# A change to a kernel

A Trainium2 kernel in raw Bass. Each change is traced through the code before it is run; then its result is given, and at the end why.

## The inputs

From the reference program:

~~~python
D_MODEL = 2048
BATCH = 1
SEQ = 256
DEPTH = 2
MEM_TOKENS = 256
EPS = 1e-6
ROPE_THETA = 10000.0
Q_BLOCK = 128
MLA_HEADS = D_MODEL // 256
QK_NOPE_DIM = 128
QK_ROPE_DIM = 64
QK_HEAD_DIM = QK_NOPE_DIM + QK_ROPE_DIM
V_HEAD_DIM = 128
Q_LORA_RANK = D_MODEL // 4
KV_LORA_RANK = D_MODEL // 8
MLA_WIDTH = MLA_HEADS * V_HEAD_DIM
CONV_WIDTH = D_MODEL // 4
CONV_K = 3
MEM_HEADS = 4
MEM_HEAD_DIM = D_MODEL // 16
MEM_WIDTH = MEM_HEADS * MEM_HEAD_DIM
MIX_WIDTH = MLA_WIDTH + CONV_WIDTH + MEM_WIDTH
IN_SPLITS = (Q_LORA_RANK, KV_LORA_RANK, QK_ROPE_DIM, CONV_WIDTH, CONV_WIDTH, CONV_WIDTH, MEM_WIDTH, MIX_WIDTH)
IN_COLS = Q_LORA_RANK + KV_LORA_RANK + QK_ROPE_DIM + 3 * CONV_WIDTH + MEM_WIDTH + MIX_WIDTH
DEPTH_2 = 1
GRID_W = 64
CTX_LEN = 256
N_MIXERS = 3
N_MOD = 6
MLP_HIDDEN = 4 * D_MODEL
NORM_EPS = 1e-6
FNET_GROUPS = 8
FNET_GROUP_DIM = D_MODEL // FNET_GROUPS
HGRN_EXPAND = 128
HGRN_HEADS = D_MODEL // HGRN_EXPAND
HGRN_DK = HGRN_EXPAND
HGRN_CHUNK = 16
def setup_inputs(seed=0):
    out = dict(first_inputs(seed))
    for name, value in second_inputs(seed + 1).items():
        if name != "x":
            out[name + "_2"] = value
    return out
def setup_inputs(seed=0):
    import zlib
    import numpy as np
    out = dict(_drawn_inputs(seed))
    spreads = {}
    factors = {'q_norm_g': 8.0, 'kv_norm_g': 8.0, 'mem_norm_g': 8.0, 'b_mod_2': 6.4, 'norm_g_2': 4.31}
    for name, (base, spread) in spreads.items():
        noise = np.random.default_rng([zlib.crc32(name.encode()), seed]).standard_normal(out[name].shape)
        drawn = base * np.exp(spread * noise) if base else spread * noise
        out[name] = __import__('jax').numpy.asarray(drawn.astype(out[name].dtype))
    for name, factor in factors.items():
        out[name] = (out[name] * factor).astype(out[name].dtype)
    return out
~~~

## The kernel

This version passes the check below. Parts that the changes do not touch are left out, as marked.

~~~python
from contextlib import ExitStack
import concourse.bass as bass
from concourse import mybir
F32 = mybir.dt.float32
F32R = mybir.dt.float32r
I32 = mybir.dt.int32
BF16 = mybir.dt.bfloat16
ALU = mybir.AluOpType
ACT = mybir.ActivationFunctionType
AX_X = mybir.AxisListType.X
P = 128
D = 2048
SEQ = 256
MT = SEQ // P
KT = D // P
DEPTH = 2
HEADS, NOPE, ROPE, VD = 8, 128, 64, 128
QHEAD = NOPE + ROPE
QL, KVL = 512, 256
QLT, KVT = QL // P, KVL // P
CW = 512
CT = CW // P
MH = 4
EPS = 1e-6
NMOD = 6
MODCOLS = NMOD * D
C_Q = 0
C_KV = C_Q + QL
C_GB = C_KV + KVL + ROPE
C_GC = C_GB + CW
C_XIN = C_GC + CW
C_QM = C_XIN + CW
C_GATE = C_QM + MH * P
UNITW = 2048
RAW = 4
HIR = 4
AHEAD = 3
GROUPS = (
# ... lines 39 to 44 left out
NG = len(GROUPS)
UNIT_AT = [sum(g[3] for g in GROUPS[:i]) for i in range(NG + 1)]
LU = UNIT_AT[-1]
LH = 2 * LU
H_AT = [2 * u for u in UNIT_AT]
G_OF = {name: i for i, name in reversed(list(enumerate(g[0] for g in GROUPS)))}
ENDED = {H_AT[g + 1]: g for g in range(NG)}
MK_END = H_AT[1] - 2
assert LU % RAW == 0 and LH % HIR == 0 and NG % 2 == 1
FN_H = DEPTH * LH
ML_H = FN_H + 32
END_H = ML_H + 4 * 64
def acc_of(g):
    return (g + 1) % 2
def group_of(s):
    return max(g for g in range(NG) if H_AT[g] <= s)
ACT_READS = [g for g in range(NG) if GROUPS[g][1] != "FP"]
DVE_READS = [g for g in range(NG) if GROUPS[g][0] in ("mem", "uq", "wo") or GROUPS[g][1] == "FP"]
PAIRED = [g for g in range(NG) if GROUPS[g][1] == "FP"]
def act_reads(l, g):
    return l * len(ACT_READS) + sum(r <= g for r in ACT_READS)
def dve_reads(l, g):
    return l * len(DVE_READS) + sum(r <= g for r in DVE_READS)
ACT0, DVE0 = act_reads(DEPTH - 1, NG - 1), dve_reads(DEPTH - 1, NG - 1)
DVE1 = DVE0 + 4
BY_TOKEN = (FN_H - 8, ML_H - 8, END_H - 8)
def free_after(step):
    late = any(s + 4 <= step < s + 8 for s in BY_TOKEN)
    return step - (2 if late else 1) * HIR + 1
def stage_end(step):
    return min(s + 8 for s in BY_TOKEN if step < s + 8)
GATE_PART = (2, 0, 1, 3)
QK_AT = [59 + 3 * h for h in range(HEADS)] + [84 + 3 * h for h in range(MH)]
NH = HEADS + MH
WARM = 20
PT_LAG, PV_LAG = 4, 6
NORM_LAG, T_LAG, HI_LAG, KPE_LAG = 2, 4, 5, 6
C_CONV = 2 * KT + QLT + KVT
G_CONST = C_CONV + 3 * CT + 10
X_SQ_AT = ((6, 8), (2, 3))
X_N_AT = ((10, 11), (5, 6))
X_T_AT = (14, 9)
LAT_AT = (H_AT[G_OF["qlat"] + 1], H_AT[G_OF["kvlat"] + 1])
MSQ_AT = (2, 3, 10, 11)
MADD_AT = (3, 12, 13)
MSUM_AT, MROT_AT, MROW_AT, MSCALE_AT = 22, 24, 26, 30
MEM_AT = {f: (0, 1, 4, 5, 7, 9)[f // 2 - 2] for f in range(4, KT)}
MEM_HEAD = {f: LH - 10 + 2 * f for f in range(4)}
MOD_PASS = ((0, 4, 0), (2 * D, 2, 64), (3 * D, 4, 96), (5 * D, 2, 160))
MOD_UNITS = 192
MRING = 3
MOD_LEAD = 4
M3_BUSY = {q + PV_LAG for q in QK_AT}
HEAVY = ({21, 24, 26, 28, 30, 31, 32, 33, 39, 40, 41, 42, 44, 45, 46, 48, 49, 51, 52, 54, 55, 56, 63} | set(range(64, 69)) | {72, 77, 84, 91, 98, 119, 126, 133}
         | {e + i for e in (88, 96, 104, 112) for i in range(2)} | {120, 128, 136})
HEAVY_FIRST = {18}
def mod_slots():
    for l in range(DEPTH):
        for s in range(LH):
            if l == 0 and s in HEAVY_FIRST:
                continue
            if (18 <= s < 139 and s not in HEAVY or l and s in (3, 6, 7)) and l * LH + s < BY_TOKEN[0] - 3:
                yield l * LH + s
    for s in range(1, 22):
        if s % 8:
            yield FN_H + s
    for q in range(2):
        for s in range(64):
            if s % 8 in (2, 3, 5, 6) and (q or s > 8):
                yield ML_H + 64 * q + s
def may_sum(step):
    if step < FN_H:
        s = step % LH
        return 18 <= s < LH - 1 and s not in M3_BUSY and s - 1 not in M3_BUSY and step < BY_TOKEN[0] - 1
    if step < ML_H:
        return step < BY_TOKEN[1] - 1
    return 37 <= (step - ML_H) % 64 <= 44
MOD_LAST = [p[2] for p in MOD_PASS[1:]] + [MOD_UNITS]
def pass_of(j):
    return max(c for c, p in enumerate(MOD_PASS) if p[2] <= j)
def mod_plan():
    units, sums, free = {}, {}, -1
    for step in mod_slots():
        if len(units) == MOD_UNITS or step <= free:
            continue
        units[step] = len(units)
        if len(units) in MOD_LAST:
            free = step + 3
            while not may_sum(free):
                free += 1
            sums[free] = MOD_LAST.index(len(units))
    return units, sums
MOD_AT, MOD_SUM = mod_plan()
assert len(MOD_AT) == MOD_UNITS and len(MOD_SUM) == len(MOD_PASS)
MOD_END = {c: step for step, c in MOD_SUM.items()}
CV_AT = (4, 5, 9, 10)
ANG_AT = (6, 8, 12, 15)
GATE_ROW = (114, 116, 118, 121)
assert MOD_END[1] < LH + GATE_ROW[0] and MOD_END[2] < BY_TOKEN[1]
IDLE = 24
XN_PART = (slice(0, 512), slice(512, 1024), slice(1024, D))
LAST = (slice(0, D // 2), slice(D // 2, 3 * D // 4), slice(3 * D // 4, D))
PI = 3.1415925
INV_TURN = 0.15915494309189535
ROUNDER = 12582912.0
TURN_PARTS = (6.28125, 0.001934051513671875, 1.255422830581665e-06, 2.430840251310684e-10)
def half_of(step):
    if step >= FN_H:
        return 1024
    g = GROUPS[group_of(step % LH)]
    return g[2] * g[4] // 2
def build_program(nc, x, memt, positions, small, w_in, w_uq, w_ukv, w_mk, w_mv, w_o, post_g,
                  consts, rope_c, dft, cvec, bmod, ng2, w_mod, w_fnet, w_mlp_in, w_mlp_out, out):
    scratch = nc.dram_tensor("mod_rows", [2 * KT, P], F32).ap()
    ctx = ExitStack()
    with ctx:
        origin = nc.sbuf_base + (-nc.sbuf_base) % 64
        def at(name, shape, kb, dt=F32):
            return nc.alloc_sbuf_tensor_at(name, shape, dt, offset=origin + int(kb * 1024))
        def sem(name):
            return ctx.enter_context(nc.semaphore(name))
        H = at("H", [P, 2, KT, SEQ], 0, F32R)
        Y = at("Y", [P, 2, KT, SEQ], 32, F32R)
        Hhi, Hlo, Yhi, Ylo = H[:, 0], H[:, 1], Y[:, 0], Y[:, 1]
        raw = [at(f"raw{i}", [P, UNITW], 64 + 8 * i) for i in range(RAW)]
        wlo = [at(f"wlo{i}", [P, UNITW], 64 + 8 * i, F32R) for i in range(RAW)]
        whi = [at(f"whi{i}", [P, UNITW // 2], 96 + 4 * i, F32R) for i in range(HIR)]
        X = at("X", [P, MT, D], 112)
        A = 128
        qlh = at("qlh", [P, QLT, SEQ], A, F32R)
        qll = at("qll", [P, QLT, SEQ], A + 4, F32R)
        kvh = at("kvh", [P, KVT, SEQ], A + 8, F32R)
        kvl = at("kvl", [P, KVT, SEQ], A + 10, F32R)
        prob = at("prob", [P, 2, MT, SEQ], A)
        probT = at("probT", [P, MT, SEQ], A + 4)
        U = at("U", [P, CT, SEQ + 2], A + 6)
        gate = at("gate", [P, CT, SEQ], A + 6)
        junk = at("junk", [P, D], A, BF16)
        memr = at("memr", [P, 2, 4, SEQ], A + 4)
        rows = [at(f"rows{i}", [KT, P], A + 10 + i) for i in range(2)]
        O = at("O", [P, KT, SEQ], A + 12)
# ... lines 186 to 197 left out
        V = at("V", [P, MT, HEADS * VD], A + 42)
# ... lines 199 to 212 left out
        AB = at("AB", [P, KT, SEQ], 32)
# ... lines 214 to 235 left out
        R = at("R", [P, 2 * KT], m + 1.4375)
        A1 = at("A1", [P, KT], m + 1.5625)
        S1 = at("S1", [P, KT], m + 1.625)
        A2 = at("A2", [P, KT], m + 1.6875)
        cv = at("cv", [P, 3 * KT], m + 1.75)
        ropev = at("ropev", [P, 2], m + 1.9375)
        sc = at("sc", [P, 96], m + 1.96875)
        SS, MS, RS = 0, 4, 8
        LS, LM, LR = 12, 16, 20
        NM, RSUM, RINV = 24, 28, 32
        OM, OR = 46, 48
        POW, EPSC, MX = 50, 52, 54
        PS, PN, XP, XN = 64, 5, 80, 3
        cvx = at("cvx", [P, 96], m + 2.34375)
        assert origin + (m + 2.71875) * 1024 <= nc.sbuf_top
        banks = ctx.enter_context(nc.psum_tensor("banks", [P, 8, 512], F32))
        flat_banks = banks.rearrange("p b n -> p (b n)")
        acc = [flat_banks[:, 1024 * i:1024 * (i + 1)] for i in range(2)]
        M = [banks[:, 4 + i, :] for i in range(4)]
        pair = [flat_banks[:, 1024 * i:1024 * (i + 1)] for i in range(4)]
        MODCOL = 480
        def bank(g):
            return banks[:, g, :]
# ... lines 259 to 276 left out
        LN = ("ss", "rstd", "norm", "T", "hi", "lo")
# ... lines 278 to 284 left out
        mod_in = [sem(f"mod_in{i}") for i in range(MRING)]
        mod_used, mod_T, mod_out = map(sem, ("mod_used", "mod_T", "mod_out"))
        r_ready, r_T, rows_ready, rows_out = map(sem, ("r_ready", "r_T", "rows_ready", "rows_out"))
        row_in = [sem(f"row_in{i}") for i in range(2)]
        token_done, row_out, x_part = map(sem, ("token_done", "row_out", "x_part"))
        csx_ready, ab_ps, ab_out, ab_val, f_ps, f_pq, f_mix, f_hi, f_lo = map(sem, (
            "csx_ready", "ab_ps", "ab_out", "ab_val", "f_ps", "f_pq", "f_mix", "f_hi", "f_lo"))
        x2_xn, x2_T, x2_val, x2_hi, x2_lo = map(sem, ("x2_xn", "x2_T", "x2_val", "x2_hi", "x2_lo"))
        x_copied, x_sum, conv_in, conv_out = map(sem, ("x_copied", "x_sum", "conv_in", "conv_out"))
# ... lines 294 to 299 left out
        def flat(ap):
            return ap.rearrange("p h n -> p (h n)")
        def load_unit(sp, u, dst, src):
            if u >= RAW:
                sp.wait_ge(half_used, 2 * (u - RAW) + 2)
            sp.dma_start(dst, src).then_inc(raw_in[u % RAW], 16)
        def loaded(step):
            u = step // 2
            return (third_in, 16) if step == 4 else (raw_in[u % RAW], 16 * (u // RAW + 1))
        def tile_loaded(k):
            return (raw_in[0] if k == 3 else tile_in[k], 16)
        def first_part(sems, k):
            return (sems[1], k // 2 + 1) if k % 2 else (sems[0], k // 2 + 1)
        def weight_rows(w, k0, nk, c0, n):
            return w[k0 * P:(k0 + nk) * P, c0:c0 + n].rearrange("(k p) n -> p k n", p=P)
        def slot(u, nk, n):
            return raw[u % RAW][:, 0:nk * n].rearrange("p (k n) -> p k n", k=nk)
        def hi_part(step, n):
            for i, s in enumerate(BY_TOKEN):
                if s <= step < s + 4:
                    return early[i][:, step - s, 0:n]
            return whi[step % HIR][:, 0:n]
        def split_hi(act, step):
            u, n = step // 2, half_of(step)
            arrived, n_in = loaded(step)
            act.wait_ge(arrived, n_in)
            if step >= HIR:
                act.wait_ge(half_used, free_after(step))
            nc.scalar.activation(hi_part(step, n), raw[u % RAW][:, (step % 2) * n:(step % 2) * n + n],
                                 ACT.Copy).then_inc(hi_ready, 1)
        def split_lo(dve, step):
            u, n = step // 2, half_of(step)
            dve.wait_ge(hi_ready, step + 1)
            part = slice((step % 2) * n, (step % 2) * n + n)
            nc.vector.tensor_tensor(wlo[u % RAW][:, part], raw[u % RAW][:, part],
                                    hi_part(step, n).bitcast(F32), ALU.subtract).then_inc(lo_ready, 1)
        def mm(o, a, b, start, stop):
            return nc.tensor.matmul(o, a, b, start=start, stop=stop, skip_group_check=True)
        def halves(step, width, nk):
            n = nk * width
            hi = hi_part(step, n).rearrange("p (k n) -> p k n", n=width)
            lo = wlo[step // 2 % RAW][:, (step % 2) * n:(step % 2) * n + n].rearrange("p (k n) -> p k n", n=width)
            return hi, lo
        def fm_half(step, ps, act_in, cols, k0, nk, first, last, width, only=None):
            hi, lo = halves(step, width, nk)
            ah, al = act_in
            for kk in only or range(nk):
                k = k0 + kk
                for t, col in enumerate(cols):
                    o = ps[:, t * SEQ:(t + 1) * SEQ]
                    mm(o, col(hi[:, kk, :]), ah[:, k, :], first and kk == 0 and t % 2 == 0, False)
                    mm(o, col(hi[:, kk, :]), al[:, k, :], False, False)
                    w = mm(o, col(lo[:, kk, :]), ah[:, k, :], False, last and kk == nk - 1)
            return w
        def tm_half(step, ps, act_in, k0, nk, first, last, width, tokens=range(MT)):
            hi, lo = halves(step, width, nk)
            ah, al = act_in
            for kk in range(nk):
                k = k0 + kk
                for t in tokens:
                    o = ps[:, t * 512:t * 512 + width]
                    tok = slice(t * P, (t + 1) * P)
                    mm(o, ah[:, k, tok], hi[:, kk, :], first and kk == 0, False)
                    mm(o, ah[:, k, tok], lo[:, kk, :], False, False)
                    w = mm(o, al[:, k, tok], hi[:, kk, :], False, last and kk == nk - 1)
            return w
        def paired(l, g):
            return l * len(PAIRED) + PAIRED.index(g) + 1
        def pair_of(o, hi, lo, k, narrow_first, first, last):
            if narrow_first:
                mm(o[:, 0:SEQ], lo, Hhi[:, k, :], first, False)
                return mm(o, hi, H[:, :, k, :], False, last)
            mm(o, hi, H[:, :, k, :], first, False)
            return mm(o[:, 0:SEQ], lo, Hhi[:, k, :], False, last)
        def fp_half(step, ps, k0, nk, first, last):
            hi, lo = halves(step, 256, nk)
            for kk in range(nk):
                k = k0 + kk
                for t in range(2):
                    cols = slice(t * P, (t + 1) * P)
                    w = pair_of(ps[:, 512 * t:512 * t + 512], hi[:, kk, cols], lo[:, kk, cols], k, t % 2 == 1, first and kk == 0, last and kk == nk - 1)
            return w
        def pair_half(step, b0, k0, nk, first, last, only=None):
            hi, lo = halves(step, 512, nk)
            for kk in only or range(nk):
                k = k0 + kk
                for t in range(4):
                    cols = slice(t * P, (t + 1) * P)
                    w = pair_of(banks[:, b0 + t, :], hi[:, kk, cols], lo[:, kk, cols], k, t % 2 == 1, first and kk == 0, last and kk == nk - 1)
            return w
        def ukv_half(step, ps, k, first, last):
            hi, lo = halves(step, 512, 1)
            fm_half(step, ps, (kvh, kvl), [lambda w: w[:, 0:NOPE], lambda w: w[:, 256:256 + NOPE]], k, 1, first, last, 512)
            def vcols(w):
                return w[:, 0, :].rearrange("p (h c) -> p h c", h=2)[:, :, NOPE:NOPE + VD]
            for t in range(MT):
                o = ps[:, 512 + t * SEQ:512 + (t + 1) * SEQ].rearrange("p (h c) -> p h c", h=2)
                tok = slice(t * P, (t + 1) * P)
                mm(o, kvh[:, k, tok], vcols(hi), first and t == 0, False)
                mm(o, kvh[:, k, tok], vcols(lo), False, False)
                w = mm(o, kvl[:, k, tok], vcols(hi), False, last)
            return w
        def latent_tile(w, k):
            return M[2 * w + k // 2][:, k % 2 * SEQ:(k % 2 + 1) * SEQ]
        def x2_place(f):
            return bank(4 + f // 2 % 4)[:, f % 2 * SEQ:(f % 2 + 1) * SEQ]
        four = [lambda w, t=t: w[:, t * P:(t + 1) * P] for t in range(4)]
        def mem_tile(l, f):
            return memx[:, f, :] if l == 0 else memr[:, f // 4 % 2, f % 4, :]
        def mod(i):
            return modT[:, i * KT:(i + 1) * KT]
        def ng(i):
            return ngs[:, i * KT:(i + 1) * KT]
        block = ctx.enter_context(nc.Block())
        @block.sync
        def _(sp):
            mem_w = (w_mk, w_mv)
            def load_mods(step):
                for s in (step, step + 1):
                    if s in MOD_AT:
                        j = MOD_AT[s]
                        if j >= MRING:
                            sp.wait_ge(mod_used, j - MRING + 1)
                        col, groups, j0 = MOD_PASS[pass_of(j)]
                        n, k = P // groups, (j - j0) * (P // groups)
                        sp.dma_start(modw[j % MRING][:, :], w_mod[k:k + n, col:col + 1024 * groups].rearrange(
                            "n (e c) -> n e c", e=groups)).then_inc(mod_in[j % MRING], 16)
            def load_mem(b):
                sp.dma_start(memr[:, b % 2, :, :], memt[4 * b:4 * b + 4].rearrange("k p n -> p k n")).then_inc(memr_in[b % 2], 16)
            def load_memx(b):
                sp.dma_start(memx[:, 4 * b:4 * b + 4, :], memt[4 * b:4 * b + 4].rearrange("k p n -> p k n")).then_inc(mem_in[b], 16)
# ... lines 431 to 487 left out
            for i in range(4):
                u = FN_H // 2 + i
                load_unit(sp, u, slot(u, 4, 512), weight_rows(w_fnet, 4 * i, 4, 0, 512))
                load_mods(2 * u - MOD_LEAD)
            for n in range(1, 4):
                for i in range(4):
                    u = FN_H // 2 + 4 * n + i
                    load_unit(sp, u, slot(u, 4, 512), weight_rows(w_fnet, 4 * i, 4, 512 * n, 512))
                    load_mods(2 * u - MOD_LEAD)
            for q in range(4):
                for n in range(8):
                    for i in range(4):
                        u = ML_H // 2 + 32 * q + 4 * n + i
                        w = w_mlp_in[:, D * q:D * (q + 1)] if n < 4 else w_mlp_out[D * q:D * (q + 1), :]
                        load_unit(sp, u, slot(u, 4, 512), weight_rows(w, 4 * i, 4, 512 * (n % 4), 512))
# ... lines 503 to 517 left out
            def power(m0, r0, done, n=1):
                nc.gpsimd.tensor_tensor(sc[:, r0:r0 + n], sc[:, m0:m0 + n], sc[:, POW:POW + n], ALU.pow).then_inc(done, 1)
            def rstd(s0, m0, r0, done):
                nc.gpsimd.tensor_tensor(sc[:, m0:m0 + 2], sc[:, s0:s0 + 2], sc[:, EPSC:EPSC + 2], ALU.add).then_inc(pool_step, 1)
                pool.wait_ge(pool_step, next(n_rstd))
                power(m0, r0, done, 2)
# ... lines 524 to 543 left out
        def _(act):
            def square(t, n):
                nc.scalar.activation(junk[:, :], X[:, t, :], ACT.Square, scale=D ** -0.5,
                                     accum_out=sc[:, SS + 2 + t:SS + 3 + t]).then_inc(sq_step, 1)
                act.wait_ge(sq_step, n)
            def row_square(tile, n, t):
                q = junk[:, t * 512 + 1024 * (n % 2):(t + 1) * 512 + 1024 * (n % 2)]
                nc.scalar.activation(q, tile, ACT.Square, scale=D ** -0.5,
                                     accum_out=sc[:, PS + PN * t + n:PS + PN * t + n + 1]).then_inc(row_sq, 1)
            def row_squares(tiles, n):
                for t in range(MT):
                    row_square(tiles[t], n, t)
            def x_squares(stage, t):
                for c in range(2):
                    act.wait_ge(x_new, 2 + 4 * stage + 2 * t + c + 1)
                    nc.scalar.activation(junk[:, 1024 * c:1024 * (c + 1)], X[:, t, 1024 * c:1024 * (c + 1)], ACT.Square, scale=D ** -0.5,
                                         accum_out=sc[:, XP + XN * t + c:XP + XN * t + c + 1]).then_inc(x_part, 1)
                act.wait_ge(x_part, 4 * stage + 2 * t + 2)
            def token_end(stage, t):
                if t == 0:
                    act.wait_ge(token_done, stage + 1)
                else:
                    act.wait_ge(half_used, BY_TOKEN[stage] + 8)
            def round_mem(l, f):
                if l == 0:
                    act.wait_ge(mem_first[f] if f < 3 else mem_in[f // 4], 16)
                else:
                    act.wait_ge(memr_in[f // 4 % 2], 16 * (f // 8 + 1))
                if f >= 8:
                    act.wait_ge(half_used, l * LH + 4 * (f // 4 - 2) + 3 + f % 4 // 2)
                nc.scalar.activation(memh[:, f % 8, :], mem_tile(l, f), ACT.Copy,
                                     scale=gs[:, KT + f:KT + f + 1]).then_inc(mem_hi, 1)
# ... lines 576 to 591 left out
            def write_row(i):
                act.wait_ge(rows_ready, i + 1)
                act.dma_start(scratch[i * KT:(i + 1) * KT, :], rows[i][:, :]).then_inc(rows_out, 16)
            def spread_row(i):
                part = scratch[i * KT:(i + 1) * KT, :]
                act.wait_ge(rows_out, 16 * i + 16)
                act.dma_start(rowb[:, :], part.rearrange("k p -> (k p)").partition_broadcast(P)).then_inc(row_in[i], 16)
            def rotary_hi(l, i):
                act.wait_ge(rope_out, l * 5 + i + 1)
                if i == 0:
                    nc.scalar.activation(krh[:, :], kr[:, :], ACT.Copy).then_inc(rope_hi, 1)
                else:
                    nc.scalar.activation(qr[0:64, 2 * i - 2, :], qpe[0:64, i - 1, :], ACT.Copy)
                    nc.scalar.activation(qr[64:128, 2 * i - 1, :], qpe[64:128, i - 1, :], ACT.Copy).then_inc(rope_hi, 1)
            def ended(act, l, g):
                name = GROUPS[g][0]
                a = acc[acc_of(g)]
                i = g - G_OF[name]
                act.wait_ge(half_used, l * LH + H_AT[g + 1])
                if name == "mem":
                    for t in range(MT):
# ... lines 613 to 660 left out
            def latent_hi(l, w, nt):
                hi = (qlh, kvh)[w]
                for k in range(nt):
                    if k % 2 == 0:
                        act.wait_ge(lat[w]["T"], l * nt // 2 + k // 2 + 1)
                    r = (QLT if w else 0) + k
                    nc.scalar.activation(hi[:, k, :], latent_tile(w, k), ACT.Copy, scale=gs[:, 2 * KT + r:2 * KT + r + 1]).then_inc(lat[w]["hi"], 1)
            for l in range(DEPTH):
                base = l * LH
                for s in range(LH):
                    if base + s + AHEAD < stage_end(base + s):
                        split_hi(act, base + s + AHEAD)
# ... lines 673 to 750 left out
                    if s in ENDED:
                        ended(act, l, ENDED[s])
                    if l == DEPTH - 1 and s == GATE_ROW[2]:
                        act.wait_ge(r_T, 1)
                        nc.scalar.activation(rows[0][:, :], M[0][0:KT, 0:P], ACT.Copy).then_inc(rows_ready, 1)
                        write_row(0)
                    if l == DEPTH - 1 and s == GATE_ROW[3]:
                        spread_row(0)
                    for i in range(8):
# ... lines 760 to 780 left out
            for s in range(AHEAD):
                split_hi(act, FN_H + s)
            act.wait_ge(row_sq, 2 * 4 * DEPTH)
            act.sem_inc(acc_act, 1)
# ... lines 785 to 789 left out
            for g in range(KT // 2 + 2):
                if g < KT // 2:
                    act.wait_ge(f_ps, g + 1)
                    if g >= 2:
                        act.wait_ge(f_mix, g - 1)
                    nc.scalar.activation(flat(pq[:, g % 2, :, :]), bank(g), ACT.Copy).then_inc(f_pq, 1)
                if g >= 2:
                    act.wait_ge(f_mix, g - 1)
                    nc.scalar.activation(Hhi[:, 2 * g - 4:2 * g - 2, :], mix[:, g % 2, :, :], ACT.Copy).then_inc(f_hi, 1)
            for s in range(32):
                if FN_H + s + AHEAD < ML_H:
                    split_hi(act, FN_H + s + AHEAD)
                if s and s % 8 == 0:
                    n = s // 8 - 1
                    act.wait_ge(half_used, FN_H + s)
                    row_squares([acc[n % 2][:, t * 512:(t + 1) * 512] for t in range(MT)], n)
                    act.wait_ge(row_sq, 2 * (4 * DEPTH + n) + 2)
                    act.sem_inc(acc_act, 1)
            for t in range(MT):
# ... lines 809 to 811 left out
                if t == 0:
                    split_hi(act, ML_H)
                    split_hi(act, ML_H + 1)
            act.wait_ge(row_sq, 2 * 4 * (DEPTH + 1))
            act.sem_inc(acc_act, 1)
            def x2_value(p):
                act.wait_ge(x2_T, p)
                if p >= 2:
                    act.wait_ge(x2_lo, p - 1)
                for f in (2 * p, 2 * p + 1):
                    nc.scalar.activation(vtmp[:, f % 4, :], x2_place(f), ACT.Identity, scale=A2[:, f:f + 1],
                                         bias=modT[:, 3 * KT + f:3 * KT + f + 1]).then_inc(x2_val, 1)
            def x2_round(p):
                act.wait_ge(x2_val, 2 * p + 2)
                nc.scalar.activation(Hhi[:, 2 * p:2 * p + 2, :], vtmp[:, 2 * p % 4:2 * p % 4 + 2, :], ACT.Copy).then_inc(x2_hi, 1)
            for f, turned, rounded in ((0, x2_T0, x2_hi0), (1, x2_T1, x2_hi)):
                act.wait_ge(turned, 1)
                nc.scalar.activation(vtmp[:, f, :], x2_place(f), ACT.Identity, scale=A2[:, f:f + 1],
                                     bias=modT[:, 3 * KT + f:3 * KT + f + 1]).then_inc(x2_val, 1)
                act.wait_ge(x2_val, f + 1)
                nc.scalar.activation(Hhi[:, f, :], vtmp[:, f, :], ACT.Copy).then_inc(rounded, 1)
            for p in range(1, AHEAD):
                x2_value(p)
                if p == 1:
                    split_hi(act, ML_H + 2)
                x2_round(p)
            def whole_squares(j):
                act.wait_ge(acc_dve, DVE1 + 12 + j + 1)
                row_squares([otok[:, t, j * 512:(j + 1) * 512] for t in range(MT)], j)
            for q in range(4):
                base = ML_H + 64 * q
                for s in range(64):
                    more = q == 0 and s + AHEAD < KT // 2
# ... lines 845 to 868 left out
        def _(dve):
            def tt(o, a, b, op):
                return nc.vector.tensor_tensor(o, a, b, op)
            def step(ins, n):
                ins.then_inc(rope_step, 1)
                dve.wait_ge(rope_step, n)
            n_rope = 5 + len(TURN_PARTS)
            def angles(part_of):
                if part_of == 0:
                    dve.wait_ge(rope_in, 32)
                    step(nc.vector.tensor_copy(ang[:, 1, :], pos[:, :]), 1)
                    step(nc.vector.tensor_scalar(sinT[:, :], ang[:, 1, :], ropev[:, 0:1], None, ALU.mult), 2)
                    step(nc.vector.tensor_scalar(cosT[:, :], sinT[:, :], INV_TURN, ROUNDER, ALU.mult, ALU.add), 3)
                    step(nc.vector.tensor_scalar(cosT[:, :], cosT[:, :], ROUNDER, None, ALU.subtract), 4)
                    return
                for i, part in enumerate(TURN_PARTS):
                    step(nc.vector.scalar_tensor_tensor(sinT[:, :], cosT[:, :], -part, sinT[:, :], ALU.mult, ALU.add), 5 + i)
                step(nc.vector.tensor_scalar(ang[:, 0, :], sinT[:, :], -PI, PI, ALU.max, ALU.min), n_rope)
                nc.vector.tensor_scalar(ang[:, 1, :], ang[:, 0, :], 0.5, None, ALU.mult).then_inc(ang_ready, 1)
            def mem_rest(l, f):
                dve.wait_ge(mem_hi, l * KT + f + 1)
                nc.vector.scalar_tensor_tensor(meml[:, f % 8, :], mem_tile(l, f), gs[:, KT + f:KT + f + 1],
                                               memh[:, f % 8, :].bitcast(F32), ALU.mult, ALU.subtract).then_inc(mem_lo, 1)
            def residual(n):
                for t in range(MT):
                    nc.vector.scalar_tensor_tensor(X[:, t, :], otok[:, t, :], sc[:, OR + t:OR + t + 1], X[:, t, :],
                                                   ALU.mult, ALU.add).then_inc(x_new, 1)
                dve.wait_ge(x_new, 2 * n + 2)
            def token_residual(stage, t, a, gain):
                dve.wait_ge(row_sq, 2 * (4 * (DEPTH + stage) - 1) + t + 1)
                nc.vector.tensor_reduce(sc[:, OM + t:OM + t + 1], sc[:, PS + PN * t:PS + PN * t + PN], AX_X, ALU.add).then_inc(o_ms, 1)
                tt(otok[:, t, 1536:], a[:, t * 512:(t + 1) * 512], gain[:, 1536:], ALU.mult).then_inc(row_out, 1)
                dve.wait_ge(row_out, 2 * stage + t + 1)
                dve.wait_ge(o_rstd, DEPTH - 1 + 2 * stage + t + 1)
                for c in (slice(0, D // 2), slice(D // 2, D)):
                    nc.vector.scalar_tensor_tensor(X[:, t, c], otok[:, t, c], sc[:, OR + t:OR + t + 1], X[:, t, c],
                                                   ALU.mult, ALU.add).then_inc(x_new, 1)
            def token_norm(stage, t):
                dve.wait_ge(x_part, 4 * stage + 2 * t + 2)
                nc.vector.tensor_reduce(sc[:, MS + 2 + t:MS + 3 + t], sc[:, XP + XN * t:XP + XN * t + XN], AX_X, ALU.add).then_inc(x_ms, 1)
                dve.wait_ge(x_rstd, DEPTH + 2 * stage + t + 1)
            def scaled_rows(a, gain, n, squared):
                for t in range(MT):
                    dve.wait_ge(row_sq, squared + t + 1)
                    w = tt(otok[:, t, n * 512:(n + 1) * 512], a[:, t * 512:(t + 1) * 512], gain[:, n * 512:(n + 1) * 512], ALU.mult)
                return w
            def row_sums():
                return nc.vector.tensor_reduce(sc[:, OM:OM + 2], sc[:, PS:PS + MT * PN].rearrange("p (t n) -> p t n", t=MT), AX_X, ALU.add)
            def mod_unit(at_step):
# ... lines 918 to 929 left out
                else:
                    dve.wait_ge(mod_used, j)
                    nc.vector.scalar_tensor_tensor(modacc[:, :], modw[j % MRING][:, :], co, modacc[:, :],
                                                   ALU.mult, ALU.add).then_inc(mod_used, 1)
            def mod_added(at_step):
                if at_step - 1 in MOD_SUM:
                    c = MOD_SUM[at_step - 1]
                    col, groups, _ = MOD_PASS[c]
                    dve.wait_ge(mod_T, c + 1)
                    cols = modT[:, col // P:col // P + 8 * groups].rearrange("p (e t) -> p e t", e=groups)
                    tt(cols, M[3][:, MODCOL:MODCOL + 8 * groups].rearrange("p (t e) -> p e t", e=groups), cols, ALU.add).then_inc(mod_out, 1)
            def mod_step(at_step):
                if at_step in MOD_AT:
                    mod_unit(at_step)
# ... lines 944 to 955 left out
            def wo_ended(l, i):
                dve.wait_ge(post_in, 16 * l + 16)
                scaled_rows(acc[acc_of(G_OF["wo"] + i)], post, i, 2 * (4 * l + i)).then_inc(acc_dve, 1)
# ... lines 959 to 979 left out
            def halves_of(g):
                return acc[acc_of(g)].rearrange("p (t e n) -> p t e n", t=2, e=2)[:, :, 0, :]
            def rotary_lo(l, i):
                dve.wait_ge(rope_hi, l * 5 + i + 1)
                if i == 0:
                    w = tt(krl[:, :], kr[:, :], krh[:, :].bitcast(F32), ALU.subtract)
                else:
                    tt(qr[64:128, 2 * i - 2, :], qpe[0:64, i - 1, :], qr[0:64, 2 * i - 2, :].bitcast(F32), ALU.subtract)
                    w = tt(qr[0:64, 2 * i - 1, :], qpe[64:128, i - 1, :], qr[64:128, 2 * i - 1, :].bitcast(F32), ALU.subtract)
                w.then_inc(rope_lo, 1)
            def ended(l, g):
# ... lines 991 to 995 left out
                if g in DVE_READS and name != "mem":
                    dve.wait_ge(half_used, l * LH + H_AT[g + 1])
                if name == "uq":
                    dve.wait_ge(swap_in, 5 * l + i + 2)
# ... lines 1000 to 1034 left out
            def latent_rest(l, w, nt):
                lo, hi = ((qll, qlh), (kvl, kvh))[w]
                for k in range(nt):
                    if k % 2 == 0:
                        dve.wait_ge(lat[w]["hi"], l * nt + k + 2)
                    r = (QLT if w else 0) + k
                    i = nc.vector.scalar_tensor_tensor(lo[:, k, :], latent_tile(w, k), gs[:, 2 * KT + r:2 * KT + r + 1],
                                                       hi[:, k, :].bitcast(F32), ALU.mult, ALU.subtract)
                i.then_inc(lat[w]["lo"], 1)
            def rotary_keys(l):
                dve.wait_ge(swap_in, 5 * l + 1)
                tt(kr[:, :], M[0][:, 0:SEQ], cosT[:, :], ALU.mult)
                tt(swap[:, :], swap[:, :], sinT[:, :], ALU.mult).then_inc(rope_prod, 1)
                dve.wait_ge(rope_prod, 5 * l + 1)
                tt(kr[:, :], kr[:, :], swap[:, :], ALU.add).then_inc(rope_out, 1)
                dve.wait_ge(rope_out, 5 * l + 1)
            for l in range(DEPTH):
                base = l * LH
                for s in range(LH):
                    mod_added(base + s)
                    if s == H_AT[G_OF["wo"]] + 3:
                        gate_ended(l, 7, 3)
# ... lines 1057 to 1153 left out
                    for t in range(CT):
                        if s == H_AT[G_OF["xin"] + 2] + 1 + t:
                            o = O[:, HEADS + t, :]
                            for tap in range(3):
# ... lines 1158 to 1163 left out
                                dve.wait_ge(conv_step, 12 * l + 3 * t + tap + 1)
                    if l == DEPTH - 1 and s == GATE_ROW[0]:
                        dve.wait_ge(mod_out, 2)
                        tt(R[:, 0:KT], mod(2), ng(1), ALU.mult).then_inc(r_ready, 1)
                        nc.vector.scalar_tensor_tensor(A1[:, :], mod(1), 1.0, ng(0), ALU.add, ALU.mult)
                        nc.vector.tensor_scalar(S1[:, :], mod(0), float(SEQ), None, ALU.mult)
                    for i in range(8):
                        part_of = s - H_AT[G_OF["gate"] + i + 1]
                        if 1 <= part_of < (3 if i == 7 else 4):
                            gate_ended(l, i, part_of)
            dve.wait_ge(acc_dve, DVE0 - 1)
            dve.wait_ge(dft_in, 16)
            for t in range(MT):
                token_residual(0, t, acc[acc_of(NG - 1)], post)
                token_norm(0, t)
                nc.vector.tensor_scalar(csx[:, t, :], cs[:, t, :], sc[:, RS + 2 + t:RS + 3 + t], None, ALU.mult).then_inc(csx_ready, 1)
            dve.wait_ge(row_out, 2)
            dve.sem_inc(acc_dve, 1)
            for s in range(AHEAD):
                split_lo(dve, FN_H + s)
            for g in range(KT // 2):
                dve.wait_ge(ab_out, g + 1)
                tt(AB[:, 2 * g:2 * g + 2, 0], AB[:, 2 * g:2 * g + 2, 0], S1[:, 2 * g:2 * g + 2], ALU.add).then_inc(ab_val, 1)
            for g in range(KT // 2 + 2):
                if g >= 2:
                    dve.wait_ge(f_hi, g - 1)
                    tt(Hlo[:, 2 * g - 4:2 * g - 2, :], mix[:, g % 2, :, :], Hhi[:, 2 * g - 4:2 * g - 2, :].bitcast(F32),
                       ALU.subtract).then_inc(f_lo, 1)
                if g < KT // 2:
                    if g >= 2:
                        dve.wait_ge(f_lo, g - 1)
                    dve.wait_ge(f_pq, g + 1)
                    both_out, both = mix[:, g % 2, :, :], pq[:, g % 2, :, :]
                    even, odd = both[:, :, 1:P], both[:, :, P + 1:]
                    nc.vector.tensor_copy(both_out[:, :, 0:P + 1:P], both[:, :, 0:P + 1:P])
                    tt(both_out[:, :, 1:P], even, odd, ALU.subtract)
                    tt(both_out[:, :, SEQ - 1:P:-1], even, odd, ALU.add).then_inc(f_mix, 1)
            for s in range(32):
                mod_added(FN_H + s)
                if FN_H + s + AHEAD < ML_H:
                    split_lo(dve, FN_H + s + AHEAD)
                mod_step(FN_H + s)
                if s and s % 8 == 0:
                    i = s // 8 - 1
                    if i == 0:
                        dve.wait_ge(row_in[0], 16)
                    scaled_rows(acc[i % 2], rowb, i, 2 * (4 * DEPTH + i)).then_inc(acc_dve, 1)
            dve.wait_ge(mod_out, 3)
            nc.vector.scalar_tensor_tensor(A2[:, :], mod(4), 1.0, ng(2), ALU.add, ALU.mult)
            dve.wait_ge(acc_dve, DVE0 + 3)
            for t in range(MT):
                if t:
                    split_lo(dve, ML_H)
                token_residual(1, t, acc[1], rowb)
                if t:
                    split_lo(dve, ML_H + 1)
                token_norm(1, t)
                for c in XN_PART if t else (slice(0, D // 2), slice(D // 2, D)):
                    nc.vector.tensor_scalar(xn[:, t, c], X[:, t, c], sc[:, RS + 2 + t:RS + 3 + t], None, ALU.mult).then_inc(x2_xn, 1)
            dve.wait_ge(row_out, 4)
            dve.sem_inc(acc_dve, 1)
            def x2_rest(p):
                dve.wait_ge(x2_hi, p + 1)
                tt(Hlo[:, 2 * p:2 * p + 2, :], vtmp[:, 2 * p % 4:2 * p % 4 + 2, :], Hhi[:, 2 * p:2 * p + 2, :].bitcast(F32),
                   ALU.subtract).then_inc(x2_lo, 1)
            for f, rounded, left in ((0, x2_hi0, x2_lo0), (1, x2_hi, x2_lo)):
                dve.wait_ge(rounded, 1)
                tt(Hlo[:, f, :], vtmp[:, f, :], Hhi[:, f, :].bitcast(F32), ALU.subtract).then_inc(left, 1)
            for p in range(1, AHEAD):
                x2_rest(p)
                if p == 1:
                    split_lo(dve, ML_H + 2)
            def final_gain(j):
                if j == 0:
                    dve.wait_ge(row_in[1], 16)
                dve.wait_ge(acc_dve, DVE1 + 12 + j + 1)
                for t in range(MT):
                    c = slice(j * 512, (j + 1) * 512)
                    w = tt(fin[:, t, c], otok[:, t, c], rowb[:, c], ALU.mult)
                w.then_inc(fin_step, 1)
            for q in range(4):
                base = ML_H + 64 * q
                for s in range(65 if q < 3 else 64):
                    if s < 64:
                        mod_added(base + s)
                    if s < 64 and base + s + AHEAD < END_H:
                        split_lo(dve, base + s + AHEAD)
                    if q == 0 and s + AHEAD < KT // 2:
                        x2_rest(s + AHEAD)
                    if s < 64:
                        mod_step(base + s)
                    if q == 2 and s == 2:
                        dve.wait_ge(mod_out, 4)
                        tt(R[:, KT:], mod(5), ng(3), ALU.mult).then_inc(r_ready, 1)
                    if q == 3 and s in (42, 50, 61):
                        final_gain((s - 42) // 8 if s < 61 else 2)
# ... lines 1260 to 1299 left out
        def _(pe):
# ... lines 1301 to 1333 left out
            def sums_read(at_step):
                n = sum(t < at_step for t in MOD_SUM)
                if n:
                    pe.wait_ge(mod_out, n)
            def mod_sums(at_step):
                c = MOD_SUM[at_step]
                groups = MOD_PASS[c][1]
                pe.wait_ge(mod_used, MOD_LAST[c])
                pe.wait_ge(sel_set, 1)
                own = sel[:, 0:4] if groups == 4 else sel[:, 4:6]
                for t in range(8):
                    i = mm(M[3][:, MODCOL + groups * t:MODCOL + groups * (t + 1)], modacc[:, t * P:(t + 1) * P], own, True, True)
                i.then_inc(mod_T, 1)
            for l in range(DEPTH):
                base = l * LH
                for s in range(LH if l + 1 < DEPTH else LH - 8):
                    if l == 0 and s == MSUM_AT:
                        pe.wait_ge(mem_add, 5)
# ... lines 1352 to 1419 left out
                    for h in range(NH):
# ... lines 1421 to 1423 left out
                        if s == QK_AT[h]:
# ... lines 1425 to 1443 left out
                            i.then_inc(S_ready, 1)
                    if l == DEPTH - 1 and s == GATE_ROW[1]:
                        pe.wait_ge(r_ready, 1)
                        pe.wait_ge(o_out, DEPTH * NH)
                        nc.tensor.transpose(M[0][0:KT, 0:P], R[:, 0:KT], ident[:, :]).then_inc(r_T, 1)
                    if base + s in MOD_SUM:
                        pe.wait_ge(x_lo, (l + 1) * KT)
                        heads = sum(q + PV_LAG < s for q in QK_AT)
                        if heads:
                            pe.wait_ge(o_out, l * NH + heads)
                        mod_sums(base + s)
                    g = group_of(s)
                    name, kind, width, units, nk = GROUPS[g]
# ... lines 1457 to 1509 left out
            def by_token(stage, ps, act_in):
                for t in range(MT):
                    for i in range(8):
                        step = BY_TOKEN[stage] + i
                        if t == 0:
                            if stage == 0:
                                pe.wait_ge(y_lo, (DEPTH - 1) * 4 + GATE_PART.index(i // 2) + 1)
                            pe.wait_ge(lo_ready, step + 1)
                        w = tm_half(step, ps, act_in, 2 * i, 2, i == 0, i == 7, 512, [t])
                        if t:
                            w.then_inc(half_used, 1)
                        elif i == 7:
                            w.then_inc(token_done, 1)
# ... lines 1523 to 1527 left out
            pe.wait_ge(rows_ready, 1)
            sums_read(FN_H)
            for t in range(MT):
                pe.wait_ge(csx_ready, t + 1)
                for g in (0, 1, 4, 5, 6, 7, 2, 3) if t == 0 else range(KT // 2):
                    if t == 0 and g in (2, 3):
                        pe.wait_ge(row_out, g - 1)
                    for j in range(2):
                        f = 2 * g + j
                        o = bank(g)[:, j * SEQ:(j + 1) * SEQ]
                        rows_of = X[:, t, f * P:(f + 1) * P]
                        mm(o[:, even], rows_of, csx[:, t, 0:P + 1], j == 0 and t == 0, False)
                        i = mm(o[:, odd], rows_of, csx[:, t, SEQ + 1:SEQ + P], False, t == MT - 1)
                    if t == MT - 1:
                        i.then_inc(ab_ps, 1)
            for g in range(KT // 2):
                pe.wait_ge(ab_val, g + 1)
                for j in range(2):
                    o = bank(g)[:, j * SEQ:(j + 1) * SEQ]
                    for i in range(2):
                        mm(o[:, even], cs[:, i, j * P:(j + 1) * P], AB[:, 2 * g + i, even], j == 0 and i == 0, False)
                        w = mm(o[:, odd], cs[:, i, SEQ + j * P:SEQ + (j + 1) * P], AB[:, 2 * g + i, odd], False, i == 1)
                w.then_inc(f_ps, 1)
            for s in range(24):
                n = s // 8
                step = FN_H + s
                if step in MOD_SUM:
                    pe.wait_ge(f_pq, KT // 2)
                    mod_sums(step)
                if s % 8 == 0:
                    if n < 2:
                        pe.wait_ge(f_pq, 2 * n + 2)
                    else:
                        pe.wait_ge(acc_act, ACT0 + n - 1)
                        pe.wait_ge(acc_dve, DVE0 + n - 1)
                pe.wait_ge(f_lo, min(s + 1, KT // 2))
                pe.wait_ge(lo_ready, step + 1)
                tm_half(step, acc[n % 2], (Hhi, Hlo), 2 * (s % 8), 2, s % 8 == 0, s % 8 == 7, 512).then_inc(half_used, 1)
            def x2_tile(f, t):
                return nc.tensor.transpose(x2_place(f)[:, t * P:(t + 1) * P], xn[:, t, f * P:(f + 1) * P], ident[:, :])
            pe.wait_ge(acc_act, ACT0 + 2)
            pe.wait_ge(acc_dve, DVE0 + 2)
            by_token(1, acc[1], (Hhi, Hlo))
            pe.wait_ge(mod_out, 3)
            pe.wait_ge(acc_dve, DVE0 + 3)
            pe.wait_ge(x2_xn, 1)
            for f in range(8):
                x2_tile(f, 0)
            pe.wait_ge(acc_act, ACT0 + 3)
            for i in range(IDLE):
                mm(banks[:, i % 2, :], Hhi[:, 0, 0:P], Hhi[:, 0:2, :], True, True)
            pe.wait_ge(x2_xn, 3)
            x2_tile(0, 1).then_inc(x2_T0, 1)
            for f in range(2, 8):
                if f == 4:
                    pe.wait_ge(x2_xn, 4)
                w = x2_tile(f, 1)
                if f % 2:
                    w.then_inc(x2_T, 1)
            pe.wait_ge(x2_val, 1)
            x2_tile(1, 1).then_inc(x2_T1, 1)
            for q in range(4):
                for s in range(64 if q < 3 else 56):
                    n = s // 8
                    step = ML_H + 64 * q + s
                    if step in MOD_SUM:
                        pe.wait_ge(m_pre, 4 * q + 4)
                        mod_sums(step)
                    if q == 2 and s == 38:
                        pe.wait_ge(m_pre, 4 * q + 4)
                        pe.wait_ge(r_ready, 2)
                        nc.tensor.transpose(M[3][0:KT, 0:P], R[:, KT:], ident[:, :]).then_inc(r_T, 1)
                    if s % 8 == 0:
                        if n < 2:
                            if q:
                                pe.wait_ge(acc_dve, DVE1 + 4 * (q - 1) + 2 * n + 2)
                            elif n:
                                pe.wait_ge(x2_val, KT)
                        elif n < 4:
                            pe.wait_ge(m_pre, 4 * q + n - 1)
                        else:
                            pe.wait_ge(m_pre, 4 * q + (3 if n < 6 else 4))
                    if q < 2 and n == 7 and s % 8 == 0:
                        sums_read(step)
                    if q == 2 and n == 7 and s % 8 == 0:
                        pe.wait_ge(rows_ready, 2)
                    if q == 0 and 1 <= s < 8:
                        pe.wait_ge(x2_lo, s + 1)
                    if n == 4:
                        pe.wait_ge(m_lo, 4 * q + (s - 32) // 2 + 1)
                    pe.wait_ge(lo_ready, step + 1)
                    k0 = 2 * (s % 8)
                    if n < 4:
                        if step == ML_H:
                            pe.wait_ge(x2_lo0, 1)
                            pair_half(step, 0, 0, 2, True, False, [0])
# ... lines 1624 to 1630 left out
                    if q == 0 and s < 4:
                        pe.wait_ge(x2_xn, 2 + len(XN_PART))
                        pe.wait_ge(x2_val, 2 * s + 2)
                        for f in (8 + 2 * s, 9 + 2 * s):
                            for t in range(MT):
                                w = x2_tile(f, t)
                        w.then_inc(x2_T, 1)
            pe.wait_ge(m_pre, 16)
            by_token(2, pair[3], (Yhi, Ylo))
def kernel(**inputs):
# ... lines 1641 to 1644 left out
    def fm(v):
        return np.ascontiguousarray(np.moveaxis(v.reshape(*v.shape[:-1], -1, P), -1, -2))
# ... lines 1647 to 1652 left out
    sign = np.tile(np.repeat(np.array([-1.0, 1.0], np.float32), half), 2)
    rope_c = np.stack([np.tile(freq, P // half), sign], axis=1).astype(np.float32)
# ... lines 1655 to 1670 left out
    aps = {k: nc.dram_tensor(f"in_{k}", v.shape, mybir.dt.from_np(v.dtype), kind="ExternalInput").ap() for k, v in arrays.items()}
    out = nc.dram_tensor("out_0", [SEQ, D], F32, kind="ExternalOutput").ap()
# ... lines 1673 to 1676 left out
~~~

## The check

Each version is built for the chip and then run in the instruction-level simulator with its race detector on. The run must end, and the outputs must be finite and agree with the reference within bounds. A version can fail by a data race, a semaphore race, a deadlock, NaN or inf, wrong values, a read of memory that it has not written, or a refusal by the build. The simulator fills memory that was never written with NaN and refuses most reads of bytes that still belong to an earlier tile.

## Change 1, to the kernel above

~~~diff
--- before.py
+++ after.py
@@ -98,6 +98,7 @@
 HEAVY = ({21, 24, 26, 28, 30, 31, 32, 33, 39, 40, 41, 42, 44, 45, 46, 48, 49, 51, 52, 54, 55, 56, 63} | set(range(64, 69)) | {72, 77, 84, 91, 98, 119, 126, 133}
          | {e + i for e in (88, 96, 104, 112) for i in range(2)} | {120, 128, 136})
 HEAVY_FIRST = {18}
+BEFORE_MLP = ML_H - 0.5
 def mod_slots():
     for l in range(DEPTH):
         for s in range(LH):
@@ -117,7 +118,7 @@
         s = step % LH
         return 18 <= s < LH - 1 and s not in M3_BUSY and s - 1 not in M3_BUSY and step < BY_TOKEN[0] - 1
     if step < ML_H:
-        return step < BY_TOKEN[1] - 1
+        return step == BEFORE_MLP
     return 37 <= (step - ML_H) % 64 <= 44
 MOD_LAST = [p[2] for p in MOD_PASS[1:]] + [MOD_UNITS]
 def pass_of(j):
@@ -129,7 +130,7 @@
             continue
         units[step] = len(units)
         if len(units) in MOD_LAST:
-            free = step + 3
+            free = BEFORE_MLP if FN_H <= step < ML_H else step + 3
             while not may_sum(free):
                 free += 1
             sums[free] = MOD_LAST.index(len(units))
@@ -140,8 +141,8 @@
 CV_AT = (4, 5, 9, 10)
 ANG_AT = (6, 8, 12, 15)
 GATE_ROW = (114, 116, 118, 121)
-assert MOD_END[1] < LH + GATE_ROW[0] and MOD_END[2] < BY_TOKEN[1]
-IDLE = 24
+assert MOD_END[1] < LH + GATE_ROW[0] and MOD_END[2] == BEFORE_MLP
+IDLE = 16
 XN_PART = (slice(0, 512), slice(512, 1024), slice(1024, D))
 LAST = (slice(0, D // 2), slice(D // 2, 3 * D // 4), slice(3 * D // 4, D))
 PI = 3.1415925
@@ -1208,8 +1209,6 @@
                     if i == 0:
                         dve.wait_ge(row_in[0], 16)
                     scaled_rows(acc[i % 2], rowb, i, 2 * (4 * DEPTH + i)).then_inc(acc_dve, 1)
-            dve.wait_ge(mod_out, 3)
-            nc.vector.scalar_tensor_tensor(A2[:, :], mod(4), 1.0, ng(2), ALU.add, ALU.mult)
             dve.wait_ge(acc_dve, DVE0 + 3)
             for t in range(MT):
                 if t:
@@ -1217,6 +1216,9 @@
                 token_residual(1, t, acc[1], rowb)
                 if t:
                     split_lo(dve, ML_H + 1)
+                    mod_added(BEFORE_MLP + 1)
+                    dve.wait_ge(mod_out, 3)
+                    nc.vector.scalar_tensor_tensor(A2[:, :], mod(4), 1.0, ng(2), ALU.add, ALU.mult)
                 token_norm(1, t)
                 for c in XN_PART if t else (slice(0, D // 2), slice(D // 2, D)):
                     nc.vector.tensor_scalar(xn[:, t, c], X[:, t, c], sc[:, RS + 2 + t:RS + 3 + t], None, ALU.mult).then_inc(x2_xn, 1)
@@ -1568,14 +1570,18 @@
             pe.wait_ge(acc_act, ACT0 + 2)
             pe.wait_ge(acc_dve, DVE0 + 2)
             by_token(1, acc[1], (Hhi, Hlo))
-            pe.wait_ge(mod_out, 3)
+            pe.wait_ge(f_pq, KT // 2)
+            mod_sums(BEFORE_MLP)
             pe.wait_ge(acc_dve, DVE0 + 3)
             pe.wait_ge(x2_xn, 1)
-            for f in range(8):
+            for f in range(6):
                 x2_tile(f, 0)
             pe.wait_ge(acc_act, ACT0 + 3)
             for i in range(IDLE):
                 mm(banks[:, i % 2, :], Hhi[:, 0, 0:P], Hhi[:, 0:2, :], True, True)
+            pe.wait_ge(mod_out, 3)
+            for f in range(6, 8):
+                x2_tile(f, 0)
             pe.wait_ge(x2_xn, 3)
             x2_tile(0, 1).then_inc(x2_T0, 1)
             for f in range(2, 8):
~~~

### Trace

1. Hunks in order.
   - A new constant `BEFORE_MLP = ML_H - 0.5`.
   - `may_sum` inside the FN range accepts only that value.
   - `mod_plan` jumps `free` to it for a pass that ends in the FN range.
   - The assert becomes `MOD_END[2] == BEFORE_MLP`, and `IDLE` goes from 24 to 16 (banks 0 and 1).
   - On the Vector queue, the wait on `mod_out` 3 and the `A2` write move from before the token loop into its `t == 1` trip, with `mod_added(BEFORE_MLP + 1)` in front.
   - On the tensor queue, `mod_sums(BEFORE_MLP)` follows `by_token(1, ...)`, the `mod_out` 3 wait moves behind the idle matmuls, and `x2_tile(6, 0)` and `x2_tile(7, 0)` move behind that wait (bank 7).

2. Does the assert hold? `GROUPS` is left out. The `wo` marks 120, 128, 136 in `HEAVY` and the bound 139 fit LH = 144, so FN_H = 288, ML_H = 320, `BY_TOKEN` = (280, 312, 568).
   - Layer 0, s = 18..138, has 121 steps. 47 are in `HEAVY` and 18 is skipped, so 73 slots.
   - Unit 63 is the 64th slot, s = 125. `free` = 128, `may_sum(128)` holds, and pass 0 sums there.
   - Eight slots follow (129..132, 134, 135, 137, 138), then layer 1 gives 3, 6, 7, then 21 slots from 18 to 60. Unit 95 is at s = 60, and its sum at s = 63.
   - Pass 2 takes s = 69..132 of layer 1: 64 steps less 17 heavy, 47 units. The other 17 use FN steps 1..7, 9..15, 17, 18, 19, so unit 159 sits at step 307.

   The old plan then gave 310, which satisfies the old bound 312, so the count agrees with the passing code. Now `FN_H <= 307 < ML_H`, so `free` = 319.5, `may_sum(319.5)` is true at once, and `sums[319.5] = 2`. The assert holds.

3. Does pass 3 still fit? Slots up to 319.5 are skipped. The old `free` of 310 already skipped the last FN slots, 308 and 309. Pass 3 therefore begins at step 330 in both versions: 28 units in q = 0, four in q = 1 ending at step 390, and the sum at 320 + 64 + 37 = 421. That precedes q = 2's `dve.wait_ge(mod_out, 4)`. Unit steps and loads do not move.

4. Is the fractional key met exactly once on each queue?
   - Integer loops test `step in MOD_SUM` with integers, so 319.5 never matches there.
   - `mod_added(BEFORE_MLP + 1)` computes 320.5 - 1 = 319.5, exact in floating point.
   - `mod_added(320)` in the MLP loop looks for 319 and finds nothing.
   - `sums_read(FN_H)` counts keys below 288, giving 2. `sums_read(376)` counts 3, the new key included.

   One producer, one consumer.

5. `mod_sums(319.5)`: c = 2, groups = 4. It waits `mod_used` 160, which the Vector queue reaches at step 307, before its token loop. The eight matmuls write `M[3][:, 480:512]`, bank 7, and the last increments `mod_T` to 3. Who used bank 7 before? `bank(7)` held the `f_ps` product read by ScalarE into `pq`. `pe.wait_ge(f_pq, KT // 2)` stands directly in front and covers that read. `by_token(1)` itself writes `acc[1]`, banks 2 and 3, so its readers are elsewhere.

6. Could `modacc` be overwritten before this later sum? The Vector engine's next unit is 160 at step 330, and before that its own queue passes `dve.wait_ge(mod_T, c + 1)` with c + 1 = 3. That closes the write-after-read. The address of `modacc` is in left-out lines, so an alias with a buffer written between steps 310 and 320 cannot be excluded by print. Nothing printed suggests one.

7. PSUM bank 7 between `mod_added` (Vector read) and transposes. The Trainium skill's page "PSUM — Partial Sum Buffer" says two engines on one bank and quadrant at once collide, even at different columns. `x2_place(f)` is bank `4 + f // 2 % 4`: f = 0..5 use banks 4, 5, 6, and f = 6, 7 use bank 7. The early loop is now `range(6)`, so bank 7 stays untouched. The tiles for 6 and 7 come after `pe.wait_ge(mod_out, 3)`, which the reading `tt(cols, M[3]...)` increments on completion. The overlap is closed by that wait.

8. Banks 4 to 6 written earlier than before, without the `mod_out` wait: are old readers done? `pe.wait_ge(f_pq, KT // 2)` precedes them too. Meanwhile `token_residual(1, 1)` reads bank 3 and `row_square` reads banks 2 and 3, disjoint from 4 to 6. The idle matmuls write banks 0 and 1, `acc[0]`, whose readers are the n = 2 square and scale. They sit behind `acc_dve` DVE0 + 3 and `acc_act` ACT0 + 3, both still waited for first. Sixteen trips instead of 24 change only how many results are discarded.

9. Deadlock? PE blocks at `mod_out` 3. That needs Vector's t = 1 trip: `split_lo(320)`, `token_residual(1, 1)`, `split_lo(321)`, `mod_T` 3.
   - The splits need `hi_ready` 322. ScalarE's `split_hi(320)` and `split_hi(321)` wait `half_used` 317 and 318, which `by_token` t = 1 supplies.
   - The residual needs `row_sq` 24, which follows `half_used` 320, also from `by_token`. It then needs `o_rstd` from the pool queue.
   - `mod_T` 3 is issued by PE before any of its new waits.

   PE's earlier `x2_xn` 1 comes from Vector's t = 0 trip, which needs `token_done` only. No arrow runs back to PE work behind the `mod_out` wait. The lines of ScalarE's token loop that are left out are unchanged.

10. `A2` and `mod(3)` readers. `A2` reads `mod(4)` right after `dve.wait_ge(mod_out, 3)`, so the same-engine read of fresh `modT` has its semaphore. ScalarE reads `A2[:, 0:1]` and `modT[:, 48]` after `x2_T0`, which PE sends after `x2_xn` 3. That increment belongs to the first Vector `xn` part of t = 1, issued after `A2` in the strict FIFO the skill describes. Between them stand `token_norm`'s reduce and its wait for the pool engine's `x_rstd`, a round trip through a later Vector instruction's completion. So the `A2` write is finished before any reader.

    Columns: pass 2 starts at 3·D / 128 = 48 with 32 columns, exactly `mod(3)` and `mod(4)`. No reader of either lies between the old place and the new one in the printed code.

11. Transpose data and counts. `x2_tile(6, 0)` and `x2_tile(7, 0)` read `xn[:, 0, 768:1024]`, inside the first part counted by `x2_xn` 1. `x2_T` still rises at f = 3, 5, 7 of token 1, and on PE's in-order stream the token 0 tiles of f = 6, 7 precede f = 7 of token 1. The transposes overwrite columns 480..511 only after the sum was read.

12. Weighing: the plan is consistent, the sum is written and read once, bank 7 is fenced on both sides, and no wait cycle appears. The riskiest new access is Vector's read of `M[3]` while PE transposes, closed by `range(6)` together with `pe.wait_ge(mod_out, 3)` before f = 6. The remaining doubt is the unseen placement of `modacc`. The forecast is a pass.

Verdict before the run: it passes the check (chance of passing: 90 in 100).

### Result

The version passed the check. It also gave the right result on a Trainium2 chip.

## Why change 1 passed

A near version failed with a data race:

~~~text
PsumBankConflict: PSUM bank conflict (core 0): DVE READ(banks) and the earlier PE WRITE(banks) both use PSUM bank 7, partitions 0-31, and nothing orders them: the earlier instruction is PE instruction #5179 and engine DVE is only synchronized with PE instructions through #5171.
Prior Instruction I-12773 :  PE Matmult out=[dt.float32@banks_set+3840:[[4096, 128], [1, 128]]] in=[dt.float32@ident_124_set:[[128, 128], [1, 128]], dt.float32@xn_77_set+896:[[4096, 128], [1, 128]]] start_tensor_calc=True stop_tensor_calc=True is_transpose=True tile_size=(128, 128) tile_position=(0, 0) 
[cut]
~~~

From that version to this one:

~~~diff
--- before.py
+++ after.py
@@ -1575,5 +1575,5 @@
             pe.wait_ge(acc_dve, DVE0 + 3)
             pe.wait_ge(x2_xn, 1)
-            for f in range(8):
+            for f in range(6):
                 x2_tile(f, 0)
             pe.wait_ge(acc_act, ACT0 + 3)
@@ -1581,4 +1581,6 @@
                 mm(banks[:, i % 2, :], Hhi[:, 0, 0:P], Hhi[:, 0:2, :], True, True)
             pe.wait_ge(mod_out, 3)
+            for f in range(6, 8):
+                x2_tile(f, 0)
             pe.wait_ge(x2_xn, 3)
             x2_tile(0, 1).then_inc(x2_T0, 1)
~~~

The change could most easily have broken in PSUM bank 7. `mod_sums(BEFORE_MLP)` leaves its sums in `M[3]`, columns 480 to 511. The Vector engine reads them in `mod_added(BEFORE_MLP + 1)`, now inside its `t == 1` trip. Meanwhile PE transposes token 0 through `x2_place`, which puts f = 6 and 7 in bank 7.

The line that keeps it right is `pe.wait_ge(mod_out, 3)` with only `range(6)` before it; tiles 6 and 7 follow. The read's `tt` itself increments `mod_out`.

The near version ran `range(8)` before that wait. Its message names a PE write at `banks_set+3840` from `xn_77_set+896`. 3840 is bank 7, column 256, and 896 is 7 · 128, so this is `x2_tile(7, 0)`. PE #5171 is likely the last sum matmul: eight transposes after it end at #5179. `mod_T` orders the read after the sums, but nothing ordered the transpose against it.

The two touch different columns (256 to 383 against 480 to 511). The deciding rule is on the skill's PSUM page, and the message applies it: two engines in one bank and 32-partition quadrant at once conflict, whatever the columns. The near version on a chip: not run.

In the old kernel the `mod_out` wait stood before all eight tiles.

The trace in hindsight. Step 7 decided it, finding the bank-7 overlap and the wait that closes it; the near version's message confirms that hazard.

Two false steps, both in step 9. It says the `t = 0` trip "needs `token_done` only". The printed trip also waits for `row_sq` 23, `o_rstd`, `x_part` and `x_rstd`, behind `acc_dve` DVE0 + 3. None of these needs PE work behind the new `mod_out` wait, so its conclusion stands. It also says PE issues `mod_T` 3 before any of its new waits, but the added `pe.wait_ge(f_pq, KT // 2)` and the waits on `mod_used` 160 and `sel_set` inside `mod_sums` come first. PE has already passed `f_lo` 8, which implies `f_pq` 8, and step 5 places `mod_used` 160 before the Vector token loop, so no cycle follows.

The slot counts recount correctly: 47 heavy, 73 slots, step 307, sum at 421. They rest on LH = 144, inferred because `GROUPS` is left out. Step 6 left the placement of `modacc` open; the simulator's pass shows no harmful alias in that run, and the chip gave the right result.

To carry over. When a wait is moved later on the tensor queue, map each matmul or transpose that now precedes it to its PSUM bank, and keep those sharing a bank and quadrant with the awaited read behind the wait, even where the columns differ.
